# A change to a kernel

A Trainium2 kernel in raw Bass. Each change is traced through the code before it is run; then its result is given, and at the end why.

## The inputs

From the reference program:

~~~python
D_MODEL = 1024
BATCH = 1
SEQ = 512
DEPTH = 4
CHUNK = 64
N_META = 16
N_MIXERS = 4
EPS = 1e-6
NEG_INF = -1e30
ROPE_BASE = 10000.0
Q_BLOCK = 128
MLA_HEADS = 8
MLA_NOPE = 128
MLA_ROPE = 64
MLA_V = 128
MLA_QK = MLA_NOPE + MLA_ROPE
MLA_Q_LORA = 384
MLA_KV_LORA = 256
HGRN_EXPAND = 128
HGRN_HEADS = D_MODEL // HGRN_EXPAND
HGRN_DK = HGRN_EXPAND
HGRN_DV = D_MODEL // HGRN_HEADS
HGRN_CHUNK = 16
S5_GROUP = 16
S5_GROUPS = D_MODEL // S5_GROUP
S5_STATE = 64
S5_DT_MIN = 1e-3
S5_DT_MAX = 1e-1
RET_HEADS = 4
RET_DK = D_MODEL // RET_HEADS
RET_DV = 2 * RET_DK
FFN_HIDDEN = 2816
CONV_WIDTH = 3
N_MLA_L = (DEPTH + 3) // 4
N_HGRN_L = (DEPTH + 2) // 4
N_S5_L = (DEPTH + 1) // 4
N_RET_L = DEPTH // 4
kernel_name = "chunk_causal_hybrid_trunk"
F32 = jnp.float32
~~~

The reference program's inputs, by name, type and shape:

~~~text
x: float32 [1, 512, 1024]
meta_tokens: float32 [16, 1024]
norm_mix_g: float32 [4, 1024]
norm_ffn_g: float32 [4, 1024]
mla_w_down: float32 [1, 1024, 704]
mla_cq_norm_g: float32 [1, 384]
mla_ckv_norm_g: float32 [1, 256]
mla_w_uq: float32 [1, 384, 1536]
mla_w_ukv: float32 [1, 256, 2048]
mla_q_head_g: float32 [1, 192]
mla_k_head_g: float32 [1, 192]
mla_w_o: float32 [1, 1024, 1024]
hgrn_w_in: float32 [1, 1024, 4096]
hgrn_lb_logits: float32 [4, 1024]
hgrn_o_norm_g: float32 [1, 128]
hgrn_w_o: float32 [1, 1024, 1024]
s5_lam_re: float32 [1, 64, 64]
s5_lam_im: float32 [1, 64, 64]
s5_log_dt: float32 [1, 64]
s5_b_re: float32 [1, 64, 64, 16]
s5_b_im: float32 [1, 64, 64, 16]
s5_c_re: float32 [1, 64, 16, 64]
s5_c_im: float32 [1, 64, 16, 64]
s5_d: float32 [1, 1024]
s5_w_glu: float32 [1, 1024, 2048]
ret_w_in: float32 [1, 1024, 6144]
ret_gn_g: float32 [1, 2048]
ret_w_o: float32 [1, 2048, 1024]
ffn_w_up: float32 [4, 1024, 5632]
ffn_conv_w: float32 [4, 3, 5632]
ffn_conv_b: float32 [4, 5632]
ffn_w_down: float32 [4, 2816, 1024]
~~~

## The kernel

This version passes the check below. Parts that the changes do not touch are left out, as marked.

~~~python
from contextlib import ExitStack
import concourse.bass as bass
from concourse import mybir
F32 = mybir.dt.float32
F32R = mybir.dt.float32r
ALU = mybir.AluOpType
ACT = mybir.ActivationFunctionType
AX = mybir.AxisListType
P = 128
D = 1024
DT = D // P
SEQ, META = 512, 16
# ... lines 13 to 26 left out
HEADS = 8
NOPE, ROPE, VDIM = 128, 64, 128
# ... lines 29 to 33 left out
RH, RDK, RDV = 4, 256, 512
# ... lines 35 to 42 left out
class Order:
    def __init__(self, sem, names, start=0):
        self.sem, self.names, self.start = sem, list(names), start
        self.index = {n: k for k, n in enumerate(self.names)}
        assert len(self.index) == len(self.names)
        self.at = 0
    def one(self, name):
        assert self.names[self.at] == name, (self.names[self.at], name)
        self.at = (self.at + 1) % len(self.names)
        return 1
# ... lines 53 to 55 left out
    def done(self, name, round_=0):
        return round_ * len(self.names) + (self.start + self.index[name] + 1)
def plan(stages):
    units = {"mla": 30, "hgrn": 40, "s5": 2 * DT, "ret": 16 * RH, "ffn": 2 * KT + 3 * DT}
# ... lines 60 to 67 left out
def trunk(nc, a, stages):
    at, n_units = plan(stages)
    n_units += 4 * DEBUG
    first = SUBLAYERS.index(stages[0])
    layer0 = min(int(s[3]) for s in stages if s[:3] == "ffn") if any(s[:3] == "ffn" for s in stages) else 0
    ctx = ExitStack()
    with ctx:
# ... lines 75 to 112 left out
        unit_done = sem("unit_done")
# ... lines 114 to 118 left out
        norm_pe_done = Order(sem("norm_pe"), ["sums", "spread"])
# ... lines 120 to 141 left out
        def round_unit(act, u0, i=0, per=0):
# ... lines 143 to 146 left out
            if u0 >= RING or per:
                act.wait_ge(unit_done, u0 + i * per - RING + 1)
# ... lines 149 to 185 left out
            def one(name, ins, wait=True):
                ins.then_inc(o.sem, o.one((pre, name)))
                if wait:
                    dve.wait_ge(o.sem, o.done((pre, name), r))
# ... lines 190 to 213 left out
        def norm_spread_pe(pe, n, g):
            pe.wait_ge(norm_dve_done.sem, norm_dve_done.done(("n", LAST), n))
            spread_pe(pe, g, rstd[:, 0:QUARTER]).then_inc(norm_pe_done.sem, norm_pe_done.one("spread"))
        def first_tiles_pe(pe, n, u0, g):
            for t in range(2):
                pe.wait_ge(lo_ready, u0 + t + 1)
                pe.wait_ge(tile_free, g + t - 2)
                project(pe, tile(g + 1 + t), (u0 + t) % RING, 0, split_tiles(xs, range(DT)), True, True, unit_done,
                        before={k: (tail_pool.sem, tail_pool.done("lo", 8 * n + k)) for k in range(DT) if t == 0})
                (norm_sum_pe if t == 0 else norm_spread_pe)(pe, n, g)
        def norm_dve(dve, n, g, scratch=ub[:, 1, 2:]):
# ... lines 225 to 227 left out
            dve.wait_ge(norm_pe_done.sem, norm_pe_done.done("spread", n))
# ... lines 229 to 259 left out
        def out_pe(pe, u0, g0, x):
            for m in range(DT):
                pe.wait_ge(lo_ready, u0 + m + 1)
                pe.wait_ge(tile_free, g0 + m - 3)
                project(pe, tile(g0 + m), (u0 + m) % RING, 0, x, True, True, unit_done)
        def out_dve(dve, n, u0, g0):
            for m in range(DT):
                dve.wait_ge(unit_done, u0 + m + 1)
# ... lines 268 to 280 left out
        def ffn_pe(pe, n, layer, u0, g0):
            x = split_tiles(xs, range(DT))
            ug, gg = u0, g0 + 1
            def up(s, i):
                pe.wait_ge(lo_ready, ug + s + 1 + i * 4)
                pe.wait_ge(tile_free, gg + s - 3 + i * 4)
                project(pe, tile(gg + s), (ug + s) % RING, 0, x, True, True, unit_done)
# ... lines 288 to 297 left out
            with pe.Fori(0, DT // 4) as i:
                for m in range(4):
                    pe.wait_ge(tile_free, gg + m - 3 + i * 4)
                    k0 = 0
                    for j, nb in enumerate(DOWN):
                        u = ug + 3 * m + j
                        pe.wait_ge(lo_ready, u + 1 + i * 12)
                        project(pe, tile(gg + m), u % RING, 0, split_tiles(hid, range(k0, k0 + nb)),
                                j == 0, j == 2, unit_done, {k - k0: w for k, w in late.items()})
                        k0 += nb
        def ffn_dve(dve, n, layer, u0, g0, last):
# ... lines 309 to 313 left out
            with dve.Fori(0, KT // 2) as i:
                for j in range(2):
                    for s in range(2):
                        q = 2 * j + s
                        cp = lambda c, q=q: convp[:, bass.ds(q + 4 * i, 1), c]
                        dve.wait_ge(unit_done, u0 + q + 1 + i * 4)
# ... lines 320 to 340 left out
            def down(m, i):
                dve.wait_ge(unit_done, ug + 3 * m + 3 + i * 12)
# ... lines 343 to 405 left out
        def mla(n, u0, g0):
# ... lines 407 to 436 left out
            uO = uH + 2 * HEADS
# ... lines 438 to 460 left out
            def walk(head, project, attend, at_):
                for k, s in enumerate(P_SEQ):
                    project(s, 0, 0, 0, gP + k)
                with at_.Fori(0, (HEADS - 2) // 2) as i:
                    for j in range(2):
                        for k, s in enumerate(X_SEQ):
                            g = gX + len(X_SEQ) * j + k
                            if isinstance(s, tuple):
# ... lines 469 to 471 left out
                for k, s in enumerate(X_SEQ):
                    g = gX + len(X_SEQ) * (HEADS - 2) + k
                    if isinstance(s, tuple):
# ... lines 475 to 480 left out
            def pe_(pe):
                first_tiles_pe(pe, n, u0, g0)
                for t in range(2, 6):
                    pe.wait_ge(lo_ready, u0 + t + 1)
                    pe.wait_ge(tile_free, g0 + 1 + t - 3)
                    project(pe, tile(g0 + 1 + t), (u0 + t) % RING, 0, split_tiles(xs, range(DT)), True, True, unit_done)
# ... lines 487 to 491 left out
                for k in range(2):
                    pe.wait_ge(l_dve.sem, l_dve.done((k, LAST)))
                    spread_pe(pe, g0 + 7 + k, lroots[k]).then_inc(l_pe.sem, l_pe.one(f"spread{k}"))
                pe.wait_ge(l_pool.sem, l_pool.done(("lo", 4)))
                cq, ckv = split_tiles(xs, range(3)), split_tiles(xs, range(3, 5))
                def proj(s, j, h0, i, g):
# ... lines 498 to 502 left out
                    elif s == "qr":
                        project(pe, tile(g), u % RING, 3, cq, True, True, unit_done)
# ... lines 505 to 507 left out
                    elif s == "vv":
                        project(pe, tile(g), (u + 1) % RING, 2, ckv, True, True, unit_done)
# ... lines 510 to 554 left out
                out_pe(pe, uO, gO, split_tiles(hid, range(HEADS)))
            def vv_at(g):
                if g < gX:
                    return g - (P_SEQ.index("sum") - P_SEQ.index("vv"))
                return g - (X_SEQ.index("sum") - X_SEQ.index("vv"))
            def t_at(g, b):
                seq = X_SEQ if g < gX + len(X_SEQ) * (HEADS - 1) else A_SEQ
                return g - (seq.index(("O", b)) - seq.index(("T", b)))
            def dve_(dve):
                norm_dve(dve, n, g0)
                for t in range(6):
                    g = g0 + 1 + t
                    dve.wait_ge(unit_done, u0 + t + 1)
# ... lines 568 to 572 left out
                for k, (a0, a1, width) in enumerate(groups):
                    dve.wait_ge(l_pe.sem, l_pe.done(f"spread{k}"))
# ... lines 575 to 586 left out
                def proj(s, j, h0, i, g):
# ... lines 588 to 599 left out
                    elif s == "vv":
                        dve.wait_ge(unit_done, uH + 2 * h0 + 2 + i * 4)
# ... lines 602 to 654 left out
                out_dve(dve, n + 1, uO, gO)
# ... lines 656 to 661 left out
            def act_(act):
# ... lines 663 to 677 left out
                def proj(s, j, h0, i, g):
# ... lines 679 to 684 left out
                    elif s == "qr":
                        act.wait_ge(unit_done, u + 1 + i * 4)
# ... lines 687 to 711 left out
                out_act(act, n + 1, uO)
# ... lines 713 to 717 left out
            def pool_(pool):
# ... lines 719 to 724 left out
                for u in range(uH, uO):
                    split_unit(pool, u + AHEAD)
                out_pool(pool, n + 1, uO)
            return {"pe": pe_, "dve": dve_, "act": act_, "pool": pool_}
        def hgrn(n, u0, g0):
            C, NC = 16, T // 16
            names = ("q16", "kinv", "kt16", "q32", "k32", "q64", "k64", "q128", "k128", "vfm", "gate", "qraw", "sigq",
# ... lines 732 to 751 left out
            def numbered(seq, g):
                out = []
                for s in seq:
                    head = s.rstrip("'") if isinstance(s, str) else s
                    out.append((head, isinstance(s, str) and s.endswith("'"), g))
# ... lines 757 to 760 left out
            PER = gX1 - gX
            assert PER % 4 == 0
            epilogue, gO = numbered(A_SEQ, gX + PER * (HEADS - 1))
            assert gO + DT == g0 + 1 + HGRN_TILES, (gO + DT - g0 - 1)
            uO = u0 + 4 * HEADS
# ... lines 766 to 783 left out
            p_dve = Order(sem("hgrn_p_dve"), ["forget", "k", "G", "tail", "q", "q16", "kinv", "kt16",
                                              "d16", "d32", "d64", "d128", "q32", "k32", "q64", "k64", "q128", "k128", "gate"])
# ... lines 786 to 791 left out
            def pe_(pe):
                first_tiles_pe(pe, n, u0, g0)
                x = split_tiles(xs, range(DT))
                def proj(s, r, i, g):
# ... lines 796 to 798 left out
                    pe.wait_ge(tile_free, g - 3 + i * PER)
                    project(pe, tile(g), (u0 + UNIT_OF[s]) % RING, 0, x, True, True, unit_done)
                def attend(s, r, i, g):
# ... lines 802 to 807 left out
                    pe.wait_ge(tile_free, g - 3 + i * PER)
# ... lines 809 to 823 left out
                    elif s == "OM":
                        pe.wait_ge(tile_free, g_of("M", g) + 1 + i * PER)
# ... lines 826 to 830 left out
                    elif s[0] == "S":
# ... lines 832 to 835 left out
                        if b < QB - 1:
                            pe.wait_ge(tile_free, g_of("VK", g) + 1 + i * PER)
                            mm = pe.matmul(f[:, 512:640], kt[:, b * P:(b + 1) * P], vt[:, b * P:(b + 1) * P],
                                           start=True, stop=True)
                    else:
# ... lines 841 to 845 left out
                        else:
                            pe.wait_ge(tile_free, g_of("OM", g) + 1 + i * PER)
# ... lines 848 to 852 left out
                out_pe(pe, uO, gO, split_tiles(hid, range(HEADS)))
            def g_of(s, g):
                seq = epilogue if g >= gX + PER * (HEADS - 1) else body
                return [x for t, next_, x in seq if t == s and not next_][0]
            def dve_(dve):
# ... lines 858 to 884 left out
                def proj(s, r, i, g):
                    R = r + i
                    if s in UNIT_OF:
                        dst = {"f": "fg", "q": "qraw", "i": "vfm", "g": "graw"}[s]
                        dve.wait_ge(unit_done, u0 + 4 * r + UNIT_OF[s] + 1 + i * 4)
# ... lines 890 to 912 left out
                    elif s == "e5":
                        dve.wait_ge(p_act.sem, p_act.done("sigg", R))
                        tt(b_["gate"], b_["graw"], b_["sigg"], ALU.mult, "gate")
                        dve.wait_ge(p_dve.sem, p_dve.done("gate", R))
# ... lines 917 to 936 left out
                def attend(s, r, i, g):
# ... lines 938 to 952 left out
                    elif s == "Q":
                        dve.wait_ge(a_pe.sem, a_pe.done(s, R))
                        gq = g_of(("O", QB - 1), g)
                        mean_rsqrt(dve, gq, [SUMS], P, root, b_["sqo"], a_dve, "f", R, free=gq + 1 + i * PER)
                    elif s == "N":
# ... lines 958 to 960 left out
                        dve.wait_ge(tile_free, g + 1 + i * PER)
                    elif s == "F":
                        dve.wait_ge(a_pool.sem, a_pool.done("lo", R) - 1)
                        tt(b_["fac"], b_["o"], b_["gate"], ALU.mult, "gated", a_dve)
                        dve.wait_ge(a_dve.sem, a_dve.done("gated", R))
                    elif s[0] == "S":
# ... lines 967 to 975 left out
                        else:
                            masked.then_inc(tile_free, 1)
                            dve.wait_ge(tile_free, g + 1 + i * PER)
# ... lines 979 to 993 left out
                out_dve(dve, n + 1, uO, gO)
            def act_(act):
# ... lines 996 to 1005 left out
                def proj(s, r, i, g):
# ... lines 1007 to 1009 left out
                    if s in ("f", "q", "g"):
                        act.wait_ge(tile_free, g + 1 + i * PER)
# ... lines 1012 to 1045 left out
                out_act(act, n + 1, uO)
            def pool_(pool):
# ... lines 1048 to 1059 left out
                out_pool(pool, n + 1, uO)
            return {"pe": pe_, "dve": dve_, "act": act_, "pool": pool_}
        def s5(n, u0, g0):
# ... lines 1063 to 1111 left out
            SETUP = [("dt", x) for x in EXP] + ["x"] + [("mag", x) for x in EXP] + \
# ... lines 1113 to 1116 left out
                ["na", "nb", "n2", "nf", "Tc0", "Ts0", "mag2", "mag4"] + \
# ... lines 1118 to 1133 left out
            def pe_(pe):
# ... lines 1135 to 1200 left out
                for m in range(2 * DT):
                    pe.wait_ge(lo_ready, u0 + m + 1)
                    pe.wait_ge(tile_free, gO + m - 3)
                    project(pe, tile(gO + m), (u0 + m) % RING, 0, split_tiles(hid, range(DT)), True, True, unit_done,
                            {k: (g_dve.sem, g_dve.done(("lo", k))) for k in range(DT) if m == 0})
            def setup_dve(dve):
# ... lines 1207 to 1280 left out
                tt("n2", t0, t0, t1, ALU.add)
# ... lines 1282 to 1330 left out
            def dve_(dve):
                norm_dve(dve, n, g0, scr[:, 0, 32:])
                dve.wait_ge(consts_in, 48)
                def one(o, name, ins):
                    ins.then_inc(o.sem, o.one(name))
# ... lines 1336 to 1395 left out
                for m in range(DT):
                    val, gate = gO + 2 * m, gO + 2 * m + 1
# ... lines 1398 to 1404 left out
                    dve.wait_ge(tile_free, gate + 1)
# ... lines 1406 to 1412 left out
            def act_(act):
# ... lines 1414 to 1432 left out
                        act.activation(KT[t % 2][32 * m:32 * m + 32, :, 32 * (C - 1 - m):P],
                                       k_bank[0:32, 0:Q * P].rearrange("p (q s) -> p q s", q=Q)[:, :, 0:32 * (m + 1)], ACT.Copy)\
                           .then_inc(k_copied, 1)
                    if t >= 2:
                        act.wait_ge(scan_dve.sem, scan_dve.done("zi", t - 2))
                    act.activation(R[t % 2][:, :, 1:], mag4[:, Q * t:Q * (t + 1)].rearrange("p (q n) -> p q n", n=1)
                                   .broadcast_to([P, Q, NC - 1]), ACT.Copy).then_inc(decay_made, 1)
                def transposed(t, c):
                    act.wait_ge(ft_pe, 2 * t + c + 1)
                    if t:
                        act.wait_ge(v_pe, t)
                    act.activation(FT[:, c], ft_bank[:, 0:Q * P].rearrange("p (q s) -> p q s", q=Q), ACT.Copy).then_inc(ft_copied, 1)
                before(0)
                for t in range(DT):
                    if t + 1 < DT:
                        before(t + 1)
                    act.wait_ge(y_pe, t + 1)
                    if t:
                        act.wait_ge(g_dve.sem, g_dve.done(("lo", t - 1)))
                    act.activation(gel.rearrange("p (n b i) -> p b i n", b=2, i=2),
                                   Y[:, :, 0:2 * NC].rearrange("p b (i n) -> p b i n", i=2), ACT.Gelu_apprx_tanh)\
                       .then_inc(gelu_made, 1)
                    act.wait_ge(gelu_made, t + 1)
                    act.activation(hid[:, t, 0], gel, ACT.Copy).then_inc(g_act.sem, g_act.one(("hi", t)))
                for m in range(DT):
                    round_unit(act, u0 + 2 * m + AHEAD)
                    if m >= 2:
                        act.wait_ge(tile_free, gO + 2 * m - 3)
                    act.wait_ge(unit_done, u0 + 2 * m + 2)
                    act.activation(halves(work[:, 8 + m % 2]), tile(gO + 2 * m + 1), ACT.Sigmoid).then_inc(o_act, 1)
                    round_unit(act, u0 + 2 * m + 1 + AHEAD)
                    tail_act_(act, n + 1, m)
            def pool_(pool):
                last_stage_over(pool, n)
                def zero(name, x):
                    pool.memset(x, 0.0).then_inc(c_pool.sem, c_pool.one(name))
                    pool.wait_ge(c_pool.sem, c_pool.done(name))
                for g in range(2):
                    zero(f"fz{g}", Fp[S5P * g:S5P * (g + 1)].rearrange("p c q m s -> p (c q m) s")[:, :, 16 - 16 * g:32 - 16 * g])
                zero("dz0", skip[32:64])
                zero("dz1", skip[64:P])
                for k in range(2):
                    for g in range(2):
                        zero(f"ez{k}{g}", EP[k][S5P * g:S5P * (g + 1)].rearrange("p c q m s -> p (c q m) s")
                             [:, :, 16 - 16 * g:32 - 16 * g])
                for k in range(2):
                    zero(f"kz{k}", KT[k])
                for k in range(2):
                    zero(f"rz{k}", R[k][:, :, 0])
                pool.wait_ge(consts_in, 48)
                pool.wait_ge(c_dve.sem, c_dve.done(("f", "ni")))
                for t in range(DT):
                    if t:
                        pool.wait_ge(ft_pe, 2 * t)
                        pool.wait_ge(k_pe, t)
                    matrix(pool, prep_f, t, Fp, C, b_in, (fre, fre, fni, fim), prep_f.names, own_a, own_b)
                for m in range(DT):
                    split_unit(pool, u0 + 2 * m + AHEAD)
                    split_unit(pool, u0 + 2 * m + 1 + AHEAD)
                    tail_pool_(pool, n + 1, m)
            return {"pe": pe_, "dve": dve_, "act": act_, "pool": pool_,
                    "setup": (load_lam, setup_act, setup_dve, setup_turns)}
        def ret(n, u0, g0):
            if "ret" not in stages:
                return {}
            flat_work = work[:].rearrange("p a b -> p (a b)")
            qrot, krot = [work[:, 0], work[:, 1]], [work[:, 2], work[:, 3]]
            ra, rb, rc, rd = (work[:, k] for k in range(4, 8))
            tab = work[:, 8:12]
            vfm = [work[:, 12 + t] for t in range(4)]
            vtok = flat_work[:, 16 * T:16 * T + 2560].rearrange("p (b d) -> p b d", d=RDV)
            gn = flat_work[:, 16 * T + 2560:16 * T + 2576]
            st_ = flat_work[:, 21 * T:25 * T]
            starts = (0, 512, 896, 1152)
            st = [st_[:, s:s + SEQ - b * P] for b, s in enumerate(starts)]
            stm = st_[0:META, 1280:1280 + T]
            mask = work[:, 25]
            fac, mu = work[:, 26], work[:, 27]
            o = [spare[:, (8 + t) * T:(9 + t) * T] for t in range(4)]
            gate = [spare[:, (12 + t) * T:(13 + t) * T] for t in range(4)]
# ... lines 1513 to 1523 stand in the diff
            gO = gE + len(END)
            assert gO + DT == g0 + 1 + RET_TILES, gO + DT - g0 - 1
            uX, uO = u0 + 12, u0 + 12 + 16 * (RH - 1)
            def walk(eng, project_, attend, out):
                for k, s in enumerate(PROJ):
                    project_(s, 0, 0, u0 + k, g0 + 1 + k)
                def sums(i):
                    for k, s in enumerate(HEAD):
                        if s[-1] == "'":
                            project_(s[:-1], 1, i, uX + UNIT[s[:-1]], gX + k)
                        else:
                            attend(s, 0, i, gX + k, HEAD)
                with eng.Fori(0, RH - 2) as i:
                    sums(i)
                    for m in range(DT):
                        out(m, 0, i, uX + 12 + m // 2, gX + len(HEAD) + m)
                sums(RH - 2)
                for k, s in enumerate(END):
                    if s[0] == "w":
                        m = int(s[1])
                        out(m, 0, RH - 2, uX + 12 + m // 2, gE + k - (RH - 2) * PER)
                    else:
                        attend(s, RH - 1, 0, gE + k, END)
                for m in range(DT):
                    out(m, RH - 1, 0, uO + m // 2, gO + m)
            consts_in, tab_in = sem("ret_consts"), sem("ret_tab")
            p_dve = Order(sem("ret_p_dve"), [c + x for c in "qk" for x in ("c", "d", "1", "a", "b", "2")])
            p_act = Order(sem("ret_p_act"), [f"silu{t}" for t in range(4)])
            a_pe = Order(sem("ret_a_pe"), ALONE + ["SPREAD"])
            a_act = Order(sem("ret_a_act"), ["VA", "VB"] + [f"sq{t}" for t in range(4)] +
# ... lines 1554 to 1560 stand in the diff
                first_tiles_pe(pe, n, u0, g0)
                x = split_tiles(xs, range(DT))
                def proj(s, r, i, u, g):
                    if s in ("q0", "q1") and r == 0:
                        return
# ... lines 1566 to 1572 stand in the diff
                    spread_pe(pe, g, fac[:, 0:QUARTER]).then_inc(a_pe.sem, a_pe.one("SPREAD"))
                def attend(s, r, i, g, seq):
                    R = r + i
                    pe.wait_ge(tile_free, g - 3 + i * PER)
                    f = flat(g)
                    if s in ("VA", "VB"):
                        for b in range(2):
                            blk = b + 2 * (s == "VB")
                            for t in range(4):
                                mm = pe.transpose(f[:, b * 512 + t * P:b * 512 + (t + 1) * P],
                                                  vfm[t][:, META + blk * P:META + (blk + 1) * P], ident[:])
                    elif s == "VM":
                        for t in range(4):
                            mm = pe.transpose(f[0:META, t * P:(t + 1) * P], vfm[t][:, 0:META], ident[:])
                    elif s == "SM":
                        pe.wait_ge(p_dve.sem, p_dve.done("k2", R))
                        for c, q0, q1 in ((0, META, T), (512, 0, META)):
                            for t in range(2):
                                mm = pe.matmul(f[0:META, c:c + q1 - q0], krot[t][:, 0:META], qrot[t][:, q0:q1],
                                               start=t == 0, stop=t == 1)
                    elif s[0] == "S":
                        for j in range(2):
                            b = int(s[1 + j])
                            k0 = META + b * P
                            for t in range(2):
                                mm = pe.matmul(f[:, j * 512:j * 512 + T - k0], krot[t][:, k0:k0 + P], qrot[t][:, k0:T],
                                               start=t == 0, stop=t == 1)
                    elif s[0] == "O":
                        t = int(s[1])
                        d = slice(t * P, (t + 1) * P)
                        if t == 0:
                            pe.wait_ge(tile_free, g_of("S23", g, seq) + 1 + i * PER)
                        pe.matmul(f[:, 512:512 + META], vtok[0:META, 4, d], stm[:, SEQ:T], start=True, stop=True)
                        pe.matmul(f[:, 0:SEQ], vtok[0:META, 4, d], stm[:, 0:SEQ], start=True, stop=False)
                        for b in range(QB):
                            mm = pe.matmul(f[:, b * P:SEQ], vtok[:, b, d], st[b], start=False, stop=b == QB - 1)
                    elif s == "MEAN":
                        pe.wait_ge(a_dve.sem, a_dve.done("s2", R))
                        for q in range(2):
                            mm = pe.matmul(tile(g)[:, q], ones[:], fac[:, q * HALF:(q + 1) * HALF], start=True, stop=True)
                    else:
                        pe.wait_ge(a_dve.sem, a_dve.done("v2", R))
                        mm = sums_pe(pe, g, SUMS, [(scr[:, 0], P)])
                    mm.then_inc(a_pe.sem, a_pe.one(s))
                def out(m, r, i, u, g):
                    split = {k: (a_pool.sem, a_pool.done(f"lo{k}", r + i)) for k in range(4) if m == 0}
                    if m % 2 == 0:
                        pe.wait_ge(lo_ready, u + 1 + i * 16)
# ... lines 1621 to 1628 stand in the diff
            def dve_(dve):
                norm_dve(dve, n, g0)
                def one(order, name, ins):
                    ins.then_inc(order.sem, order.one(name))
                def rope(c, out, r):
                    j = 2 * (c == "k")
                    one(p_dve, c + "c", dve.tensor_tensor(rc, ra, tab[:, j], ALU.mult))
                    one(p_dve, c + "d", dve.tensor_tensor(rd, rb, tab[:, j + 1], ALU.mult))
                    dve.wait_ge(p_dve.sem, p_dve.done(c + "d", r))
                    one(p_dve, c + "1", dve.tensor_tensor(out[0], rc, rd, ALU.subtract))
                    one(p_dve, c + "a", dve.tensor_tensor(ra, ra, tab[:, j + 1], ALU.mult))
                    one(p_dve, c + "b", dve.tensor_tensor(rb, rb, tab[:, j], ALU.mult))
                    dve.wait_ge(p_dve.sem, p_dve.done(c + "b", r))
                    one(p_dve, c + "2", dve.tensor_tensor(out[1], ra, rb, ALU.add))
                    dve.wait_ge(p_dve.sem, p_dve.done(c + "2", r))
                def proj(s, r, i, u, g):
                    R = r + i
                    dst = {"q0": ra, "q1": rb, "k0": ra, "k1": rb}.get(s)
                    if dst is None:
                        dst = (vfm if s[0] == "v" else gate)[int(s[1])]
                    dve.wait_ge(unit_done, u + 1 + i * 16)
                    if s == "q0":
                        dve.wait_ge(tab_in, 16 * r + 16 + i * 16)
                    dve.tensor_tensor(halves(dst), tile(g), halves(rstd[:]), ALU.mult).then_inc(tile_free, 1)
                    if s in ("q1", "k1"):
                        dve.wait_ge(tile_free, g + 1 + i * PER)
                    if s == "q1":
                        rope("q", qrot, R)
                    elif s == "k1" and r == 0:
                        rope("k", krot, R)
                def attend(s, r, i, g, seq):
                    R = r + i
                    f = flat(g)
                    dve.wait_ge(a_pe.sem, a_pe.done(s, R))
                    if s in ("VA", "VB"):
                        dve.wait_ge(a_act.sem, a_act.done(s, R))
                        dve.tensor_copy(vtok[:, 1 + 2 * (s == "VB")], f[:, 512:1024]).then_inc(tile_free, 1)
                    elif s == "VM":
                        dve.tensor_copy(vtok[0:META, 4], f[0:META, 0:512]).then_inc(tile_free, 1)
                    elif s == "SM":
                        one(a_dve, "SM", dve.tensor_copy(stm[:, 0:SEQ], f[0:META, 0:512]))
                        dve.tensor_tensor(stm[:, SEQ:T], f[0:META, 512:512 + META], mask[0:META, 0:META], ALU.mult)\
                           .then_inc(tile_free, 1)
                    elif s[0] == "S":
                        b = int(s[1])
                        w = SEQ - b * P
                        one(a_dve, f"S{b}", dve.tensor_tensor(st[b], f[:, 0:w], mask[:, 0:w], ALU.mult))
                        dve.tensor_tensor(st[b + 1], f[:, 512:512 + w - P], mask[:, 0:w - P], ALU.mult).then_inc(tile_free, 1)
                    elif s[0] == "O":
                        t = int(s[1])
                        one(a_dve, f"o{t}", dve.tensor_copy(o[t][:, 0:META], f[:, 512:512 + META]))
                        dve.tensor_copy(o[t][:, META:], f[:, 0:SEQ]).then_inc(tile_free, 1)
                        if t == 3:
                            dve.wait_ge(tile_free, g + 1 + i * PER)
                            for k in range(3):
                                one(a_dve, f"s{k}", dve.tensor_tensor(fac, o[0] if k == 0 else fac, o[k + 1], ALU.add))
                                dve.wait_ge(a_dve.sem, a_dve.done(f"s{k}", R))
                    elif s == "MEAN":
                        dve.tensor_scalar(halves(mu), tile(g), 1.0 / RDV, None, ALU.mult).then_inc(tile_free, 1)
                        dve.wait_ge(tile_free, g + 1 + i * PER)
                        for t in range(4):
                            one(a_dve, f"d{t}", dve.tensor_tensor(o[t], o[t], mu, ALU.subtract))
                        if r == 0:
                            rope("k", krot, 1 + i)
                    else:
                        mean_rsqrt(dve, g, [SUMS], RDV, fac[:, 0:QUARTER], ub[:, 1, 2:], a_dve, "f", R)
                        finish(dve, R, g, i)
                def squares(R):
                    for k in range(3):
                        dve.wait_ge(a_act.sem, a_act.done(f"sq{k + 1}", R))
                        one(a_dve, f"v{k}", dve.tensor_tensor(scr[:, 0], scr[:, 0], scr[:, k + 1], ALU.add))
                        dve.wait_ge(a_dve.sem, a_dve.done(f"v{k}", R))
                def finish(dve, R, g, i):
                    dve.wait_ge(p_act.sem, p_act.done("silu3", R))
                    dve.wait_ge(a_pe.sem, a_pe.done("SPREAD", R))
                    for t in range(4):
                        col = gn[:, 4 * R + t:4 * R + t + 1] if isinstance(R, int) else gn[:, bass.ds(R * 4 + t, 1)]
                        ins = dve.scalar_tensor_tensor(halves(o[t]), halves(o[t]), col, tile(g), ALU.mult, ALU.mult)
                        if t < 3:
# ... lines 1708 to 1716 stand in the diff
                        dve.wait_ge(unit_done, u + 1 + i * 16)
                    else:
                        dve.wait_ge(out_even, 4 * r + m // 2 + 1 + i * 4)
                    dve.tensor_tensor(halves(h[:, m]), tile(g), halves(h[:, m]), ALU.add).then_inc(tile_free, 1)
                    if r:
                        dve.wait_ge(tile_free, g + 1)
                        tail_dve_(dve, n + 1, m)
                def proj_(s, r, i, u, g):
                    proj(s, r, i, u, g)
                    if r and s == "v0":
# ... lines 1727 to 1733 stand in the diff
            def act_(act):
                last_stage_over(act, n)
                act.dma_start(mask, a["ret_mask"]).then_inc(consts_in, 16)
                act.dma_start(gn, a["ret_gn"]).then_inc(consts_in, 16)
                act.dma_start(tab, a["ret_tab"][0]).then_inc(tab_in, 16)
                def f(out, x, func, name, order=a_act, **kw):
                    act.activation(out, x, func, **kw).then_inc(order.sem, order.one(name))
                def proj(s, r, i, u, g):
                    round_unit(act, u + AHEAD, i, 16)
                    if s[0] == "g":
# ... lines 1744 to 1750 stand in the diff
                        act.wait_ge(a_dve.sem, a_dve.done(f"z{t}", R))
                        f(hid[:, t, 0], o[t], ACT.Copy, f"hi{t}")
                def attend(s, r, i, g, seq):
                    R = r + i
                    if s in ("VA", "VB"):
                        act.wait_ge(a_pe.sem, a_pe.done(s, R))
                        f(vtok[:, 2 * (s == "VB")], flat(g)[:, 0:512], ACT.Copy, s)
                        if s == "VA" and r == 0:
                            act.wait_ge(p_dve.sem, p_dve.done("k2", R))
                            act.dma_start(tab, a["ret_tab"][bass.ds(i + 1, 1)].rearrange("a p c t -> p (a c) t"))\
                               .then_inc(tab_in, 16)
                    elif s == "MEAN":
                        for t in range(4):
                            act.wait_ge(a_dve.sem, a_dve.done(f"d{t}", R))
                            f(scr[:, t], o[t], ACT.Square, f"sq{t}")
                def out(m, r, i, u, g):
                    if m % 2 == 0:
                        round_unit(act, u + AHEAD, i, 16)
                    if m == DT - 1 and isinstance(i, int) and r == 0:
                        highs(RH - 1)
                    if r:
                        tail_act_(act, n + 1, m)
                walk(act, proj, attend, out)
            def pool_(pool):
                def lows(R):
                    for t in range(4):
                        pool.wait_ge(a_act.sem, a_act.done(f"hi{t}", R))
                        pool.tensor_tensor(hid[:, t, 1], o[t], hid[:, t, 0].bitcast(F32), ALU.subtract)\
# ... lines 1779 to 1785 stand in the diff
                        split_unit(pool, u + AHEAD, i, 16)
                    if m == DT - 1 and isinstance(i, int) and r == 0:
                        lows(RH - 1)
                    if r:
                        tail_pool_(pool, n + 1, m)
                walk(pool, proj, lambda *_: None, out)
            return {"pe": pe_, "dve": dve_, "act": act_, "pool": pool_}
        makers = {"mla": mla, "hgrn": hgrn, "s5": s5, "ret": ret}
        mixer = {n: makers[kind](n, u0, g0) for n, (kind, name, u0, g0) in enumerate(at) if kind != "ffn"}
        block = ctx.enter_context(nc.Block())
        @block.sync
        def _(sp):
            sp.dma_start(gains[:], a["gains"]).then_inc(gains_in, 16)
            for m in range(DT):
                sp.dma_start(h[:, m], a["h0"][m * P:(m + 1) * P]).then_inc(h_in[m], 16)
                if m % 2 == 0:
                    load_unit(sp, m // 2)
            for name, t in (("ones", ones), ("pick", pick), ("ident", ident)):
                sp.dma_start(t[:], a[name]).then_inc(consts, 16)
            laps = n_units // RING
            with sp.Fori(1, laps) as i:
                for s in range(RING):
                    load_unit(sp, s, i, RING)
            for u in range(laps * RING, n_units):
                load_unit(sp, u)
            kind, name, u0, g0 = at[-1]
            for m in range(DT):
                sp.wait_ge(tile_free, g0 + LAST_TILES[kind] + m + 1)
                if kind != "ffn" or DEBUG:
                    sp.wait_ge(tail_pool.sem, tail_pool.done("lo", 8 * len(at) + m))
                sp.dma_start(a["out"][m * P:(m + 1) * P], h[:, m, META if a["out"].shape[1] == SEQ else 0:]).then_inc(out_written, 16)
            sp.wait_ge(out_written, 16 * DT)
        @block.tensor
        def _(pe):
            for n, (kind, name, u0, g0) in enumerate(at):
                if kind == "ffn":
                    ffn_pe(pe, n, int(name[3]) - layer0, u0, g0)
                else:
                    mixer[n]["pe"](pe)
        @block.vector
        def _(dve):
            dve.sem_inc(tile_free, 4)
            dve.memset(sqsum[:], 0.0).then_inc(sum_cleared, 1)
            dve.memset(ub[:, :, 0:2], 0.0).then_inc(pads, 1)
            if setup_of(0):
                setup_of(0)[2](dve)
                for m in range(DT):
                    setup_of(0)[3](dve, m)
            dve.wait_ge(gains_in, 16)
            for m in range(DT):
                dve.wait_ge(h_in[m], 16)
                tail_dve_(dve, 0, m)
            for n, (kind, name, u0, g0) in enumerate(at):
                last = n == len(at) - 1 and not DEBUG
                if kind == "ffn":
                    ffn_dve(dve, n, int(name[3]) - layer0, u0, g0, last)
                else:
                    mixer[n]["dve"](dve)
        @block.scalar
        def _(act):
            act.dma_start(convp[:], a["convp"][layer0]).then_inc(convp_landed, 16)
            if setup_of(0):
                setup_of(0)[0](act)
                setup_of(0)[1](act)
            for m in range(DT):
                if m in (0, 2, 4):
                    round_unit(act, m // 2)
                tail_act_(act, 0, m)
            seen = 0
            for n, (kind, name, u0, g0) in enumerate(at):
                last = n == len(at) - 1 and not DEBUG
                if kind == "ffn":
                    ffn_act(act, n, int(name[3]) - layer0, u0, g0, last)
                    seen += 1
                    if not last and n + 1 < len(at):
                        act.dma_start(convp[:], a["convp"][int(name[3]) + 1]).then_inc(convp_landed, 16)
                else:
                    mixer[n]["act"](act)
        @block.gpsimd
        def _(pool):
# ... lines 1866 to 1896 left out
def _mla_arrays(z):
    import numpy as np
    c, s = _rope(ROPE)
    def head(g):
        g1, g2 = np.split(np.asarray(g)[NOPE:], 2)
        return [np.asarray(g)[:NOPE], np.concatenate([g1, g2, g2, g1])]
# ... lines 1903 to 1939 left out
def _ret_units(z):
    import numpy as np
    w = np.asarray(z["ret_w_in"][0])
    q, k, v, g = (_blocks(x) for x in np.split(w, [RH * RDK, 2 * RH * RDK, 2 * RH * RDK + RH * RDV], 1))
    wo = _blocks(z["ret_w_o"][0])
    proj = [[_unit(b) for b in list(q[2 * h:2 * h + 2]) + list(k[2 * h:2 * h + 2]) +
             list(v[4 * h:4 * h + 4]) + list(g[4 * h:4 * h + 4])] for h in range(RH)]
    outs = [[_unit(list(wo[m, 4 * h:4 * h + 4]) + list(wo[m + 1, 4 * h:4 * h + 4])) for m in range(0, DT, 2)]
            for h in range(RH)]
    out = proj[0]
    for h in range(RH):
        out = out + (proj[h + 1] if h + 1 < RH else []) + outs[h]
    return out
def _ret_arrays(z):
# ... lines 1954 to 1957 left out
    for h in range(RH):
# ... lines 1959 to 2030 left out
~~~

## The check

Each version is built for the chip and then run in the instruction-level simulator with its race detector on. The run must end, and the outputs must be finite and agree with the reference within bounds. A version can fail by a data race, a semaphore race, a deadlock, NaN or inf, wrong values, a read of memory that it has not written, or a refusal by the build. The simulator fills memory that was never written with NaN and refuses most reads of bytes that still belong to an earlier tile.

## Change 1, to the kernel above

~~~diff
--- before.py
+++ after.py
@@ -1513,11 +1513,11 @@
             PROJ = ["q0", "q1", "k0", "k1"] + [f"v{t}" for t in range(4)] + [f"g{t}" for t in range(4)]
             UNIT = {s: k for k, s in enumerate(PROJ)}
             HEAD = ["VA", "VB", "VM", "SM", "S01", "S23", "q0'", "q1'", "O0", "O1", "O2", "O3", "k0'", "k1'", "MEAN",
-                    "v0'", "v1'", "VAR", "v2'", "v3'", "g0'", "g1'", "g2'", "g3'"]
+                    "v0'", "v1'", "v2'", "VAR", "v3'", "g0'", "g1'", "g2'", "g3'"]
             ALONE = [s for s in HEAD if s[-1] != "'"]
             PER = len(HEAD) + DT
             assert PER % 4 == 0
-            END = ["VA", "VB", "VM", "SM", "S01", "S23", "w0", "w1", "O0", "O1", "O2", "O3", "w2", "w3", "MEAN", "w4", "w5",
+            END = ["VA", "VB", "VM", "SM", "S01", "S23", "w0", "w1", "O0", "O1", "O2", "O3", "w2", "MEAN", "w3", "w4", "w5",
                    "VAR", "w6", "w7"]
             gX = g0 + 1 + len(PROJ)
             gE = gX + PER * (RH - 1) - DT
@@ -1554,7 +1554,7 @@
                           [f"hi{t}" for t in range(4)])
             a_dve = Order(sem("ret_a_dve"), ["SM", "S0", "S2"] + [f"o{t}" for t in range(4)] + ["s0", "s1", "s2"] +
                           [f"d{t}" for t in range(4)] + ["v0", "v1", "v2"] + [("f", s) for s in RSQRT] +
-                          ["n0", "n1", "n2"] + [f"z{t}" for t in range(4)])
+                          ["n0", "n1", "z0", "n2", "z1", "z2", "z3"])
             a_pool = Order(sem("ret_a_pool"), [f"lo{t}" for t in range(4)])
             out_even = sem("ret_out_even")
             def pe_(pe):
@@ -1566,7 +1566,7 @@
                     pe.wait_ge(lo_ready, u + 1 + i * 16)
                     pe.wait_ge(tile_free, g - 3 + i * PER)
                     project(pe, tile(g), u % RING, 0, x, True, True, unit_done)
-                    if r and s == "v2":
+                    if r and s == "v3":
                         spread(i, g - 1)
                 def spread(R, g):
                     pe.wait_ge(a_dve.sem, a_dve.done(("f", LAST), R))
@@ -1621,8 +1621,8 @@
                     pe.wait_ge(tile_free, g - 3 + i * PER)
                     project(pe, tile(g), u % RING, 4 * (m % 2), split_tiles(hid, range(4)), True, True,
                             unit_done if m % 2 else out_even, split)
-                    if m == DT - 1 and isinstance(i, int) and r == 0:
-                        spread(RH - 1, g + i * PER - (END.index("w7") - END.index("VAR")))
+                    if m == DT - 2 and isinstance(i, int) and r == 0:
+                        spread(RH - 1, g + i * PER - (END.index("w6") - END.index("VAR")))
                 walk(pe, proj, attend, out)
             def g_of(s, g, seq):
                 return g - (seq.index("O0") - seq.index(s))
@@ -1708,9 +1708,11 @@
                             one(a_dve, f"n{t}", ins)
                         else:
                             ins.then_inc(tile_free, 1)
+                        if t:
+                            dve.wait_ge(a_dve.sem, a_dve.done(f"n{t - 1}", R))
+                            one(a_dve, f"z{t - 1}", dve.tensor_tensor(o[t - 1], o[t - 1], gate[t - 1], ALU.mult))
                     dve.wait_ge(tile_free, g + 1 + i * PER)
-                    for t in range(4):
-                        one(a_dve, f"z{t}", dve.tensor_tensor(o[t], o[t], gate[t], ALU.mult))
+                    one(a_dve, "z3", dve.tensor_tensor(o[3], o[3], gate[3], ALU.mult))
                     dve.wait_ge(a_dve.sem, a_dve.done("z3", R))
                 def out(m, r, i, u, g):
                     if m % 2:
@@ -1727,7 +1729,7 @@
                         squares(i)
                 def out_(m, r, i, u, g):
                     out(m, r, i, u, g)
-                    if m == 4 and isinstance(i, int) and r == 0:
+                    if m == 3 and isinstance(i, int) and r == 0:
                         squares(RH - 1)
                 dve.wait_ge(consts_in, 32)
                 walk(dve, proj_, attend, out_)
@@ -1744,7 +1746,7 @@
                         t = int(s[1])
                         act.wait_ge(tile_free, g + 1 + i * PER)
                         f(gate[t], gate[t], ACT.Silu, f"silu{t}", p_act)
-                    if r and s == "v3":
+                    if r and s == "g0":
                         highs(i)
                 def highs(R):
                     for t in range(4):
@@ -1779,7 +1781,7 @@
                             .then_inc(a_pool.sem, a_pool.one(f"lo{t}"))
                 def proj(s, r, i, u, g):
                     split_unit(pool, u + AHEAD, i, 16)
-                    if r and s == "v3":
+                    if r and s == "g0":
                         lows(i)
                 def out(m, r, i, u, g):
                     if m % 2 == 0:
~~~

### Trace

1. The diff, hunk by hunk.
- HEAD: `v2'` moves ahead of `VAR`. END: `MEAN` moves ahead of `w3`.
- `a_dve` names: the tail becomes n0, n1, z0, n2, z1, z2, z3.
- PE `proj`: the loop spread runs at v3 instead of v2, with tile g - 1.
- PE `out`: the last head's spread runs at m = 6 instead of 7, with offset w6 - VAR.
- DVE `finish`: z0 to z2 are interleaved with the scalings. `o` and `gate` are touched, and z3 stays after the `tile_free` wait.
- DVE `out_`: `squares(RH-1)` runs at m = 3 instead of 4.
- ACT and Pool `proj`: `highs(i)` and `lows(i)` run at g0 instead of v3. They write `hid`.

2. Lengths. HEAD keeps 24 entries, 15 alone and 9 primed, so PER = 32 and `PER % 4 == 0` holds. END keeps 20 entries: 12 tiles of the head plus w0 to w7. Hence gE, gO and the assertion on RET_TILES are unchanged. `ALONE` keeps its relative order because only primed entries move against `VAR`, and END has the same relative order of stages, so `a_pe.one` is called in order. SPREAD comes last in `a_pe`, and it still follows VAR in both walks.

3. Does `g_of` still point right? `seq.index("O0") - seq.index(s)` is used for S23. In HEAD the indices are 8 and 5, and in END also 8 and 5. Nothing before O0 moved.

4. Spread tile in the loop. VAR is HEAD index 18 and v3' is 19, so `spread(i, g - 1)` names VAR's tile. In END, VAR is index 17 and w6 is 18. The `g` passed to `out` is gE + 18 - 2*PER, and adding i*PER with i = 2 gives gE + 18. Subtracting 1 gives gE + 17, which is VAR's tile. Both are right.

5. `finish` order. t=0 issues n0. t=1 issues n1, waits for n0 and issues z0. t=2 issues n2, waits for n1 and issues z1. t=3 increments `tile_free`, waits for n2 and issues z2. Then z3 follows the `tile_free` wait. The calls are n0, n1, z0, n2, z1, z2, z3, exactly the new list, so `Order.one` does not assert. Each z reads an `o[t]` whose writer has been waited for, which matters because the Trainium skill says the DVE DRAIN does not make a same-engine read-after-write safe. `gate` is covered by the `silu3` wait. z3 reads o[3], covered by `tile_free, g + 1 + i * PER`.

6. Could `highs(i)` at g0 deadlock? ACT at g0' waits for `tile_free` of g0', rounds through silu0 of the next head, then waits for z of this head. DVE frees g0' after `finish`, which needs silu3 of this head (already issued by ACT a head earlier), and SPREAD from PE after v3'. PE's g0' needs lo_ready from a Pool split made AHEAD units earlier. Nothing in that chain needs hi or lo of this head. `gate[0]` is overwritten by DVE after the z3 wait, so z0 has read it. No cycle appears.

7. Is `hid` free when the loop's `highs(i)` writes it? Its earlier readers on PE are the outs of the previous head. They precede VAR and SPREAD on PE, and matmuls complete in program order by the Trainium skill's TensorE page. The z wait follows SPREAD, so this `hid` write is ordered.

8. MEAN ahead of w3. PE MEAN waits for s2; DVE MEAN does d0 to d3; ACT squares wait for each d. DVE then does w3 and `squares(RH-1)`, before VAR on every walk. `v2` is produced before PE's VAR needs it: PE can pass w3, w4, w5 meanwhile. w5 (END index 16) needs the tile at index 12 (w2) freed, which DVE frees before MEAN. This closes.

9. Is `hid` free when `highs(RH-1)` writes it? w0 to w7 are outs of head 2, and each projects `split_tiles(hid, range(4))`. ACT writes `hid[:, t, 0]` at m = 7 after only `act.wait_ge(a_dve.sem, a_dve.done(f"z{t}", R))`. What z0 of head 3 implies: DVE `finish` waited for `a_pe.done("SPREAD", R)`. Before the change SPREAD was issued after the m = 7 project, so SPREAD implied that w7's matmuls had finished reading `hid`. Now PE issues: project w6, spread, project w7. SPREAD implies w6 only.

10. Is w7 ordered by something else? PE's w7 is tile index 19, whose wait is tile 15 (w4) freed. DVE freed w4 before reaching VAR, so PE starts w7 right behind the spread. w7 is odd, hence no `lo_ready` wait. Its completion increments `unit_done`. ACT's last `unit_done` wait is in `round_unit(act, u + AHEAD, i, 16)` at m = 6, for unit u + AHEAD - RING. The values of AHEAD and RING are left out, but this wait concerns the old occupant of the slot being refilled. With the unit u still in use at w7 that must be an earlier unit; waiting for u itself would make the look-ahead equal to the ring. ACT's `out` with r == 0 has no `tile_free` wait.

11. DVE side: z0 is issued after n1 of `finish`, before DVE's own w6 and w7, where `unit_done` for w7 is awaited. So z0 to z3 are all independent of w7. The interleaving brings z0 forward further. ACT's copy into `hid[:, 0, 0]` and Pool's `hid[:, t, 1]` subtraction, which waits only for hi, are therefore unordered against PE's w7 reads of head 2's `hid`. That is a write-after-read race on SBUF. If a write lands first, w7 would multiply head 3's values into head 2's weights, but the detector meets the unordered pair first.

12. Other places. VAR's spread ahead of w7 writes only VAR's tile (index 17), distinct from w7's (index 19) in the ring of four. No bank conflict arises there. `tab`, `krot` and `vtok` handling is unmoved.

13. Weighing. Ordering names, tile indices and progress all hold. The one fault is the loss of the edge w7 before SPREAD, which was the only thing shown guarding `hid` for the last head's hi and lo writes. It follows from the program's edges and not from timing, so a race detector should report it. The forecast is a data race on `hid` between ACT's `highs(RH-1)` and PE's w7.

Verdict before the run: it fails with a data race (chance of passing: 6 in 100).

### Result

The version failed with a data race.

~~~text
RaceCondition: Single-core race (core 0)
WRITE(hid_51) without proper synchronization with prior op READ(hid_51) which is PE instruction #18113, but this WRITE is only synchronized with PE instructions through #18108.
Prior Instruction I-10080 :  PE Matmult out=[dt.float32@ps_set+2048:[[4096, 128], [1, 264]]] in=[dt.float32r@hid_51_set:[[23232, 128], [1, 264]], dt.float32r@wr_53_set+3584:[[8192, 128], [1, 128]]] start_tensor_calc=False stop_tensor_calc=False tile_size=(128, 128) tile_position=(0, 0) 
Current Instruction I-17834 : ACT Activation wait:S[ret_a_dve]>=140 out=[dt.float32r@hid_51_set:[[23232, 128], [1, 528]]] in=[dt.float32@spare_65_set+4224:[[8448, 128], [1, 528]], 0, 1, 0] func=ActivationFunctionType.Copy  update:S[ret_a_act]++1
~~~

## Trying a fix

Steps 9 to 11 found it. The message's Activation, writing all 528 columns of `hid` from `spare+4224`, is hi0 of the last head; its wait `ret_a_dve>=140` reaches PE only through #18108. PE's read #18113 is from w7. The activation needs w7's `unit_done`.

~~~diff
--- before.py
+++ after.py
@@ -1770,4 +1770,5 @@
                         round_unit(act, u + AHEAD, i, 16)
                     if m == DT - 1 and isinstance(i, int) and r == 0:
+                        act.wait_ge(unit_done, u + 1 + i * 16)
                         highs(RH - 1)
                     if r:
~~~

At m = 7 with i = 2 the wait is for `u0 + 60`, the count w7 brings, so every `hi` follows the reads, and Pool's `lo` follows `hi`. PE reaches w7 without this head's `hi` or `lo`, so no cycle appears. Later `unit_done` increments come behind w7 on PE. The early spread stays. The loop's `highs(i)` already has earlier outs behind SPREAD. Left-out lines and a hidden second fault remain the risk. Chance of passing: 90 in 100.

The patched version passed the check.

The run confirms that the added wait gives ACT's `hi` writes, and Pool's `lo` writes behind them, an edge from w7; the patched version was not run on a chip. It cures the fault and keeps the early spread. The `hi` copies must come after w7's reads, as they did before the change. The loop's `highs(i)` needs no such wait: its earlier outs come before SPREAD on PE, not behind it as the text before the run puts it.

## Why change 1 failed

The deciding rule is in the code and the message: a write to `hid` needs an edge from its last reader. Before the change, SPREAD came after w7 and was that edge. The Trainium skill's architecture page says engines run in parallel and unsynchronised access is a real hazard, so a chip could get wrong sums too. Whether its timing would lose the race is not run.

The trace in hindsight. Steps 9 to 11 decided it, and they hold.

Step 2 is false in "15 alone and 9 primed": `HEAD` has 12 alone and 12 primed. The total of 24 and PER = 32 stand.

Step 10 argued about `round_unit` without AHEAD and RING, which are left out; the first result settles that doubt, since that wait gave no order after w7. The trace named no second fault, and the patched version showed none in the check.

To carry over. When a matmul that signals a semaphore is moved ahead of another PE instruction, list every wait that used the signal as proof that the overtaken instruction had finished reading, and check that each buffer rewritten after it has another edge.
